# A change to a kernel

A Trainium2 kernel in raw Bass for eight cores. Each change is traced through the code before it is run; then its result is given, and at the end why.

## The inputs

From the reference program:

~~~python
D_MODEL = 4096
BATCH = 1
SEQ = 8192
DEPTH = 1
PLE_DIM = 256
HEAD_DIM = 64
ATTN_WIDTH = D_MODEL // 2
N_Q_HEADS = ATTN_WIDTH // HEAD_DIM
GQA_GROUP = 8
N_KV_HEADS = N_Q_HEADS // GQA_GROUP
KV_WIDTH = N_KV_HEADS * HEAD_DIM
WINDOW = 128
BLOCK = 128
POOL_WINDOWS = (2, 4, 8, 16)
N_POOL_GROUPS = 4
POOL_WIDTH = D_MODEL // 2
POOL_GROUP_DIM = POOL_WIDTH // N_POOL_GROUPS
IN_WIDTH = ATTN_WIDTH + 2 * KV_WIDTH + POOL_WIDTH + 2 * D_MODEL
D_FF = 11008
CONV_WIDTH = 3
RMS_EPS = 1e-6
MASK_VALUE = -1e30
kernel_name = "hybrid_swa_sink_pool_convffn_ple"
def setup_inputs(seed: int = 0) -> dict:
    key = jax.random.key(seed)
    ks = jax.random.split(key, 24)
    f32 = jnp.float32
    def w(k, shape, fan_in):
        return jax.random.normal(k, shape, f32) * (fan_in ** -0.5)
    def gain(k, n):
        return 1.0 + 0.05 * jax.random.normal(k, (DEPTH, n), f32)
    return {
        "x": jax.random.normal(ks[0], (BATCH, SEQ, D_MODEL), f32),
        "p": jax.random.normal(ks[1], (DEPTH, BATCH, SEQ, PLE_DIM), f32),
        "norm_mix_pre": gain(ks[2], D_MODEL),
        "w_in": w(ks[3], (DEPTH, D_MODEL, IN_WIDTH), D_MODEL),
        "attn_sinks": jax.random.normal(ks[4], (DEPTH, N_Q_HEADS), f32),
        "w_pool": w(ks[5], (DEPTH, N_POOL_GROUPS, POOL_GROUP_DIM, POOL_GROUP_DIM), POOL_GROUP_DIM),
        "pool_scale": 1.0 + 0.1 * jax.random.normal(ks[6], (DEPTH, POOL_WIDTH), f32),
        "w_branch_attn": w(ks[7], (DEPTH, ATTN_WIDTH, D_MODEL), ATTN_WIDTH),
        "w_branch_pool": w(ks[8], (DEPTH, POOL_WIDTH, D_MODEL), POOL_WIDTH),
        "w_out": w(ks[9], (DEPTH, D_MODEL, D_MODEL), D_MODEL),
        "norm_mix_post": gain(ks[10], D_MODEL),
        "norm_ffn_pre": gain(ks[11], D_MODEL),
        "w_up": w(ks[12], (DEPTH, D_MODEL, 2 * D_FF), D_MODEL),
        "conv_w": w(ks[13], (DEPTH, CONV_WIDTH, 2 * D_FF), CONV_WIDTH),
        "conv_b": 0.01 * jax.random.normal(ks[14], (DEPTH, 2 * D_FF), f32),
        "w_down": w(ks[15], (DEPTH, D_FF, D_MODEL), D_FF),
        "norm_ffn_post": gain(ks[16], D_MODEL),
        "norm_ple_gate": gain(ks[17], D_MODEL),
        "w_ple_gate": w(ks[18], (DEPTH, D_MODEL, D_MODEL), D_MODEL),
        "w_ple": w(ks[19], (DEPTH, PLE_DIM, D_MODEL), PLE_DIM),
        "norm_ple_post": gain(ks[20], D_MODEL),
    }
~~~

## The kernel

This version passes the check below. Parts that the changes do not touch are left out, as marked.

~~~python
import numpy as np
from contextlib import ExitStack
import concourse.bass as bass
import concourse.mybir as mybir
from concourse.bass_utils import run_bass_kernel_spmd
F32 = mybir.dt.float32
BF16 = mybir.dt.bfloat16
AF = mybir.ActivationFunctionType
ALU = mybir.AluOpType
D = 4096
NCH = 32
DFF = 11008
NFF = 86
TOK = 1024
NE = 1026
NP = 342
HALO = 134
NH = TOK + HALO
# ... lines 19 to 31 left out
NRES = 76
NDIR = 33
XP = 256
XROW = XP + TOK
NSTREAM = NFF - NRES
def kf(ks, f):
    return [(k, f) for k in ks]
K32 = list(range(32))
K16 = list(range(16))
def up_order():
    return list(range(NRES, NFF)) + list(range(NDIR)) + list(range(NDIR, NRES))
def down_order(g):
    fresh = list(range(NDIR, NRES))
    back = [32] + list(range(16, 32)) + list(range(16))
    stream = list(range(NRES, NFF))
    out = []
    if g == 0:
        out += fresh
        for i, k in enumerate(back):
            out.append(k)
            if i % 3 == 1 and stream:
                out.append(stream.pop(0))
    else:
        for i, k in enumerate(fresh + back):
            out.append(k)
            if i % 7 == 4 and stream:
# ... lines 58 to 64 stand in the diff
POS3 = {c: i for i, c in enumerate(P3)}
def plans():
    p = {}
    p["wk"] = kf(K32, 0) + kf(K32, 1)
    p["wu"] = sum((kf(K32, f) for f in range(16)), [])
    p["wq"] = sum((kf(K32, f) for f in range(16)), [])
    p["wga"] = sum((kf(K32, f) for f in range(32)), [])
    p["wgp"] = sum((kf(K32, f) for f in range(32)), [])
    p["wba"] = sum((kf(K16, f) for f in range(32)), [])
    p["wbp"] = sum((kf(K16, f) for f in range(32)), [])
    p["wpool"] = sum((kf(range(4), f) for f in range(16)), [])
    p["wout"] = [(k, f) for k in K32 for f in (0, 1)] + sum((kf(K32, f) for f in range(2, 32)), [])
    uo = up_order()
    p["wup"] = [(k, f) for k in P1 for f in (uo[0], NFF + uo[0])] + \
        sum((kf(K32, i) + kf(K32, NFF + i) for i in uo[1:]), [])
# ... lines 80 to 86 stand in the diff
BLOCKS = {"wdnh": 4, "wpl0": 6, "wpl": 2}
def nblocks(name):
    return BLOCKS.get(name, 8)
def slab_table():
    seq, at, pos = [], {}, {}
    def seg(key, name, n):
        at.setdefault(key, len(seq))
        p0 = pos.get(name, 0)
        pos[name] = p0 + n
        seq.extend((name, p0 + i) for i in range(n))
# ... lines 97 to 114 left out
        seg(("yp", f), "wbp", 2)
    seg(("o", 0), "wout", 8)
    for f in range(2, 32):
# ... lines 118 to 126 stand in the diff
        seg(("pg", f), "wg", 4)
        seg(("pl", f), "wpl", 1)
    at["end"] = len(seq)
    return seq, at
def GATE_ORDER(f):
    return ("ga", "ya", "gp", "yp") if f > 0 else ("ga", "gp", "yp", "ya")
def bank_table():
    out, n, alt = {}, [0, 0], [0]
    def put(key, p=None):
        if p is None:
# ... lines 137 to 139 left out
        out[key] = (p, n[p])
# ... lines 141 to 162 left out
    for j in range(NFF):
# ... lines 164 to 167 left out
SLABS, AT = slab_table()
GRP = bank_table()
def end_of(key):
    n = {"k": 4, "u": 4, "pw": 2, "q": 4, "ga": 4, "gp": 4, "ya": 2, "yp": 2, "pg": 4, "pl": 1, "dn": 22, "up": 8,
         "o": 4}[key[0]]
    if key in (("o", 0), ("o", 1)):
# ... lines 174 to 179 stand in the diff
        return None
    at_ = {2: 0, 4: 1, 7: 2, 10: 3, 12: 4, 15: 5, 18: 6, 20: 7, 23: 8}
    u = at_.get(12 * (f % 2) + t)
    return None if u is None else 9 * (f // 2 - 1) + u
UNITS = 72
def unit(n):
# ... lines 186 to 191 stand in the diff
    xs = list(range(8, 20)) + list(range(21, 27))
    ahead = [("x", i, s, ("pe", o0 + 8 + 5 * i)) for i, s in enumerate(xs)]
    chain = [("r", 10 + i, 28 + i, ("pe", u0)) for i in range(8)]
    free = []
    for i in range(19):
        if 2 <= i < 10:
            free.append((P1[i] % 8, ("x", i)))
        if i < 18:
            free.append((xs[i], ("h", i)))
        else:
            free += [(free[0][0], ("x", i)), (free[1][0], ("h", i))]
    late = [(w, i) for i in range(18, 32) for w in "rx"]
# ... lines 204 to 252 stand in the diff
    for n, (w, j) in enumerate(late):
        assert n < j
        beside.append((w, j, home[n], ("x", n)))
        if w == "r":
            home[j] = home[n]
    return ahead, chain, beside
# ... lines 259 to 264 stand in the diff
        put(("xh", c), c % 9)
    for c in range(30):
        put(("mg", c), c)
# ... lines 268 to 273 left out
    for k in down_order(0):
        if k < NDIR:
            put(("ah", k), k)
    for w, i, s, f in pass2_loads():
# ... lines 278 to 284 left out
def build_nc():
    nc = bass.Bass("TRN2", target_bir_lowering=False, dynamic_dma_scratch_size=4096)
    P = plans()
    uo = up_order()
    do = [down_order(g) for g in range(16)]
    def din(name, shape, dt=F32):
        return nc.dram_tensor(name, list(shape), dt, kind="ExternalInput").ap()
    def dscr(name, shape, dt=F32):
        return nc.dram_tensor(name, list(shape), dt, kind="Internal").ap()
    xT = din("xT", [NCH, 128, XROW])
    xhal_d = din("xhal", [128, 96])
    pT_in = din("pT", [2, 128, TOK])
    wd = {n: din(n, [len(b) // nblocks(n), 128, 128 * nblocks(n)]) for n, b in P.items()}
    wv_d = din("wv", [8, 128, 1024])
    gains_d = din("gains", [128, 6 * NCH])
# ... lines 300 to 309 left out
    R2_d = dscr("r2_scr", [NCH, 128, TOK])
# ... lines 311 to 314 left out
    st = ExitStack()
    with st:
        def sb(name, shape, dt):
            return st.enter_context(nc.sbuf_tensor("sb_" + name, list(shape), dt))
        def sem(name):
            return st.enter_context(nc.semaphore("s_" + name))
# ... lines 321 to 333 left out
        rstd_b = sb("rstd_b", [128, NH], F32)
# ... lines 335 to 337 left out
        ps = st.enter_context(nc.psum_tensor("ps", [128, 8, 512], F32))
        def av(off, n, dt):
            nb = n * (4 if dt == F32 else 2)
            assert off % 4 == 0 and nb % 4 == 0 and off + nb <= ARENA, (off, nb)
            v = arena[:, off // 2:(off + nb) // 2]
            return v.bitcast(F32) if dt == F32 else v
        def avs(off, count, n, dt):
            nb = n * (4 if dt == F32 else 2)
            return [av(off + i * nb, n, dt) for i in range(count)]
# ... lines 347 to 350 left out
        O_AT = SZ_H0
        at = avs(O_AT, 16, NE, BF16)
# ... lines 353 to 360 left out
        Et = avs(O_E, 3, 1024, BF16)
        Ex = av(O_E + 6144, 16, BF16)
        rt = avs(O_E + 6208, 2, 512, F32)
        nt = avs(O_E + 6208 + 4096, 2, 512, F32)
        O_SG = O_E + 6208 + 8192
        SGA = [av(O_T, NE, F32), av(O_V, NE, F32)]
        SGP = [av(O_SG, NE, F32), av(O_V + 4104, NE, F32)]
        MST = avs(O_E, 2, NE, BF16)
        mask = av(O_SG + 4104, 2048, BF16).rearrange("p (a b) -> p a b", a=2)
        atall = arena[:, O_AT // 2:O_AT // 2 + 16 * NE].rearrange("p (c n) -> p c n", c=16)
        xh = avs(O_AT, 9, NH, F32)
        sqh = avs(O_AT + 9 * NH * 4, 2, NH, F32)
        acch = av(O_AT + 11 * NH * 4, NH, F32)
        wvt = avs(O_AT + 55808, 8, 1024, BF16)
        vraw = avs(O_E, 5, 512, F32)
        kraw = av(O_E + 10240, NH, F32)
        ut = av(O_AT, NU, F32)
        su = avs(O_AT + NU * 4, 2, NU, F32)
        mx = avs(O_AT + 3 * NU * 4, 6, NE, BF16)
        merged = avs(0, NCH, NE, BF16)
        O_S = NCH * SZ_E
        slot1 = avs(O_S, 28, NE, F32)
# ... lines 383 to 385 left out
        sq1 = avs(O_S + 27 * SL, 2, TOK, BF16)
        h1p = avs(0, NCH, NE, BF16)
        h1 = [h1p[POS1[c]] for c in range(NCH)]
        h1all = arena[:, 0:NCH * NE].rearrange("p (c n) -> p c n", c=NCH)
        late1 = [av((8 + i) * SL, NE, F32) for i in range(8)]
        O_AH = NRES * 2048
        ah = avs(0, NRES, TOK, BF16)
        ug = avs(O_AH, 2, NE, F32)
        cv = avs(O_AH + 2 * SL, 2, TOK, F32)
        gact = avs(O_AH + 2 * SL + 8192, 2, TOK, BF16)
        aout = avs(O_AH + 2 * SL + 12288, 2, TOK, BF16)
        slot = avs(0, 45, TOK, F32)
        ring = avs(38 * 4096, 6, TOK, BF16)
# ... lines 399 to 408 stand in the diff
        r3slots, _ = pass3_slots()
        r3s = [slot[s] for s in r3slots]
        L1, L2, L3 = pass1_loads(), pass2_loads(), pass3_loads()
        X1 = {i: slot1[s] for part in L1 for w, i, s, f in part if w == "x"}
# ... lines 413 to 419 stand in the diff
        RR3.update({i: slot[s] for part in L3 for w, i, s, f in part if w == "r"})
        s_w = sems("slab_in", N_BF)
        s_wv = sems("wv_in", 4)
# ... lines 423 to 430 left out
        s_rst2 = sems("r2_out", 2)
        s_ao = sems("a_out", 2)
        s_ring = sems("ring_in", 6)
# ... lines 434 to 436 left out
        s_pe = sem("slab_used")
# ... lines 438 to 452 left out
        s_sig = sem("sigmoid_act")
        s_rcopy = sem("r_copy_act")
        s_rsq = sem("r_square_act")
        s_lastsq = sem("last_square_act")
# ... lines 457 to 469 left out
        s_x = sem("x_dve")
# ... lines 471 to 475 left out
        s_acc = sem("acc_dve")
        s_free = sems("set_read", 2)
        s_pair = sems("pair_read", 4)
        def s3(ap):
            return ap.rearrange("p (h n) -> p h n", h=3)
        def s2(ap):
            return ap.rearrange("p (h n) -> p h n", h=2)
        def set_done(e, key):
            p, n = GRP[key]
            e.wait_ge(s_free[p], n)
        def bank3(key):
            return 3 * GRP[key][0]
        def psum3(key, w=NP):
            return ps[:, bank3(key):bank3(key) + 3, 0:w]
        PAIR, npair = {}, [0, 0, 0, 0]
# ... lines 491 to 499 stand in the diff
        for f in range(3):
            put_pair(("p", f), 3)
# ... lines 502 to 504 left out
        def psum2(key):
            q = PAIR[key][0]
            return ps[:, 2 * q:2 * q + 2, :]
# ... lines 508 to 514 stand in the diff
        XST = {(p, i): (i % 10, 16 * (4 * (p - 2) + i // 10 - (i % 10 > 1) * (p - 2) + 1)) for p in (2, 3) for i in range(NCH)}
        LST = {c: (c % 4, 16 * (c // 4 + 1 + (c % 4 < 2))) for c in range(30)}
# ... lines 517 to 521 left out
        for n, i in enumerate(j for j in uo if not NDIR <= j < NRES):
# ... lines 523 to 526 left out
        def up_index(i):
            return uo.index(i)
        def tensor(t):
            def slab(s):
                t.wait_ge(s_w[s % N_BF], 16 * (s // N_BF + 1))
                return wbf[s % N_BF]
            def take(key):
                p, n = GRP[key]
# ... lines 535 to 537 left out
            def take_pair(key):
                q, n = PAIR[key]
                if n > 1:
                    t.wait_ge(s_pair[q], n - 1)
                return 2 * q
            def chunk(s0, ns, b0, npc, pw, rhs, before=None):
                for i in range(ns):
                    w = slab(s0 + i)
                    nb = nblocks(SLABS[s0 + i][0])
                    for q in range(nb):
                        k = 8 * i + q
                        if before is not None:
                            before(k)
                        for h in range(npc):
                            mm = t.matmul(out=ps[:, b0 + h, 0:pw], lhsT=w[:, q * 128:(q + 1) * 128], rhs=rhs(k, h),
                                          start=(k == 0), stop=(k == 8 * ns - 9 + nb))
                    mm.then_inc(s_pe, 1)
                    yield i
            def run(steps):
                for _ in steps:
                    pass
            def scores(n):
                p, tt, s = unit(n)
                j, b0 = p // 2, (3, 5)[n % 2]
# ... lines 562 to 617 left out
            def by_thirds(f, s0):
                for h in range(3):
# ... lines 620 to 622 left out
                    for i in range(4):
# ... lines 624 to 628 left out
                        if h == 2:
                            mm.then_inc(s_pe, 1)
# ... lines 631 to 634 left out
            for i in range(4):
                w = slab(i)
                for q in range(8):
# ... lines 638 to 642 left out
                    if q == 7:
                        mm.then_inc(s_pe, 1)
# ... lines 645 to 668 left out
            def pool_maps(gi, js=range(4)):
                t.wait_ge(s_mx, 4 * gi + 4)
                for j in js:
                    f = 4 * gi + j
                    b0 = take(("pw", f))
# ... lines 674 to 681 left out
                    if j % 2:
                        mm.then_inc(s_pe, 1)
                    else:
                        mm.then_inc(s_pepw, 1)
            for f in range(16):
# ... lines 687 to 690 left out
                b0 = take(("u", f))
# ... lines 692 to 705 left out
            def gate(s, f):
# ... lines 707 to 714 left out
                b0 = take((s, f))
# ... lines 716 to 730 left out
            for i in range(8):
# ... lines 732 to 742 left out
                mm.then_inc(s_pe, 1)
            for f in range(2, 32):
                b0 = take(("o", f))
                run(chunk(AT[("o", f)], 4, b0, 3, NP, lambda k, h: merged[k][:, h * NP:(h + 1) * NP]))
            t.wait_ge(s_acc, 31)
# ... lines 748 to 757 left out
            for i in range(8):
                w = slab(AT[("up", 0)] + i)
                for q in range(8):
# ... lines 761 to 764 left out
                    if n == 0:
                        t.wait_ge(s_x, j + 1)
# ... lines 767 to 769 left out
                    if q == 7:
                        mm.then_inc(s_pe, 1)
# ... lines 772 to 779 left out
                        mm.then_inc(s_pesq, 1)
            for j in range(1, NFF):
# ... lines 782 to 788 stand in the diff
                    t.wait_ge(s_free[1], GRP["total"][1])
                for pos, k in enumerate(do[g]):
                    if pos % 4 == 0:
                        w = slab(down_slab(g, pos))
                    if k >= NRES:
                        si = stream.index((g, k))
                        t.wait_ge(s_ring[si % 6], 16 * (si // 6 + 1))
                        a = ring[si % 6]
                    else:
                        a = ah[k]
                        if g == 0:
                            if k < NDIR:
                                landed(t, ("ah", k))
                            else:
                                t.wait_ge(s_prod, up_index(k) + 1)
                    for j in range(2):
                        if pos == 0:
                            bd[j] = take_pair(("d", 2 * g + j))
                        q = 2 * (pos % 4) + j
                        for h in range(2):
                            mm = t.matmul(out=ps[:, bd[j] + h, :], lhsT=w[:, q * 128:(q + 1) * 128],
# ... lines 810 to 815 stand in the diff
                mm = t.matmul(out=ps[:, h, :], lhsT=ones_f[:], rhs=acce[:, h * 512:(h + 1) * 512], start=True, stop=True)
            mm.then_inc(s_penorm, 1)
            t.wait_ge(s_sqrt, 4)
            for f in range(3):
                take_pair(("g", f))
            for i in range(12):
                w = slab(AT[("pg", 0)] + i)
                for q in range(8):
# ... lines 824 to 831 stand in the diff
                    if q == 7:
# ... lines 833 to 839 stand in the diff
                                          start=(n == 0), stop=(n == 31))
                        mm.then_inc(s_pesq, 1)
# ... lines 842 to 844 left out
            w = slab(AT[("pl", 0)])
            for f in range(3):
                b0 = take_pair(("p", f))
                for k in range(2):
                    q = 2 * f + k
                    for h in range(2):
                        mm = t.matmul(out=ps[:, b0 + h, :], lhsT=w[:, q * 128:(q + 1) * 128],
                                      rhs=pTt[k][:, h * 512:(h + 1) * 512], start=(k == 0), stop=(k == 1))
# ... lines 853 to 859 stand in the diff
            pair_done(t, ("p", 31))
            pair_done(t, ("g", 31))
            pair_done(t, ("p", 30))
            pair_done(t, ("g", 30))
# ... lines 864 to 866 left out
        def scalar(a):
            def sqrt(dst, src):
                return a.activation(out=dst, in_=src, func=AF.Sqrt, bias=epst[:])
            for c in range(NCH):
# ... lines 871 to 873 left out
                a.activation(out=sqh[c % 2] if c else acch, in_=xh[c % 9], func=AF.Square).then_inc(s_sq, 1)
            a.wait_ge(s_pe, 4)
            a.activation(out=s3(kraw), in_=ps[:, 3:6, 0:NHP], func=AF.Copy).then_inc(s_raw, 1)
            a.wait_ge(s_pev, 1)
            for n in (2, 3, 4, 0, 1):
                if n < 4:
                    raw = a.activation(out=vraw[n], in_=ps[:, V_BANK[n], :], func=AF.Copy)
                else:
                    a.activation(out=vraw[4][:, 0:256], in_=ps[:, V_BANK[4], 0:256], func=AF.Copy)
                    raw = a.activation(out=vraw[4][0:2, 256:512], in_=ps[0:2, V_BANK[4], 256:512], func=AF.Copy)
                raw.then_inc(s_raw, 1)
            a.wait_ge(s_hsum, 1)
            sqrt(s3(rstd_b[:, 0:NH]), ps[:, 0:3, 0:NHP]).then_inc(s_sqrt, 1)
# ... lines 887 to 893 left out
            for i in range(10):
# ... lines 895 to 897 left out
                a.activation(out=vt[i][0:m, 0:512].rearrange("p (j n) -> p j n", j=4)[:, :, 64:128],
                             in_=vraw[i // 2][0:m, 256 * (i % 2):256 * (i % 2) + 256].rearrange("p (j n) -> p j n", j=4),
                             func=AF.Copy, scale=rstdT[0:m, i:i + 1]).then_inc(s_v, 1)
            def pool_maps(gi, js=range(4)):
                for j in js:
# ... lines 903 to 905 left out
                    else:
                        a.wait_ge(s_pe, (AT[("pw", 3, j // 2)] if gi == 3 else AT[("pw", gi)] + j // 2) + 1)
# ... lines 908 to 915 left out
            def weights(n):
                p, tt, s = unit(n)
                b0 = (3, 5)[n % 2]
# ... lines 919 to 921 left out
                if tt < 4:
                    a.activation(out=s2(Et[n % 3]), in_=ps[:, b0:b0 + 2, :], func=AF.Exp, scale=0.125).then_inc(s_exp, 1)
                else:
                    a.activation(out=s2(Ex), in_=ps[:, b0:b0 + 2, 0:8], func=AF.Exp, scale=0.125).then_inc(s_exp, 1)
# ... lines 926 to 957 left out
            def gate(s, f):
# ... lines 959 to 964 left out
                if s[0] == "g":
# ... lines 966 to 970 left out
                    a.activation(out=dst, in_=dst, func=AF.Sigmoid).then_inc(s_sig, 1)
# ... lines 972 to 983 left out
            for f in range(32):
                a.wait_ge(s_pe, end_of(("o", f)))
                src = psum3(("o", f))
                if f < 30:
                    if f >= 8:
                        a.wait_ge(s_rst[f % 8], 16 * (f // 8))
                    a.activation(out=s3(rs1[f % 8]), in_=src, func=AF.Copy).then_inc(s_rcopy, 1)
                    halo1(f)
                if f >= 2:
                    a.wait_ge(s_acc, f - 1)
                sq = a.activation(out=s3(sqc if f else accs), in_=src, func=AF.Square)
                if f < 30:
                    sq.then_inc(s_free[GRP[("o", f)][0]], 1)
                    a.wait_ge(s_rcopy, f + 1)
                    a.dma_start(out=R1_d[f], in_=rs1[f % 8][:, 2:NE]).then_inc(s_rst[f % 8], 16)
                else:
                    sq.then_inc(s_lastsq, 1)
                    halo1(f).then_inc(s_rcopy, 1)
            a.wait_ge(s_penorm, 1)
            sqrt(s2(rpost[:, 2:NE]), ps[:, 6:8, :])
            sqrt(rpost[:, 0:2], ps[:, bank3(("o", 30)), 400:402]).then_inc(s_sqrt, 1)
            for i in range(NCH):
                c = P1[i]
                a.wait_ge(s_x, i + 1)
                a.activation(out=h1p[i][:, 2:NE], in_=X1[i][:, 2:NE], func=AF.Copy,
# ... lines 1009 to 1011 left out
                a.activation(out=sq1[i % 2], in_=X1[i][:, 2:NE], func=AF.Square).then_inc(s_h, 1)
# ... lines 1013 to 1015 left out
            sqrt(s2(rstd_b[:, 2:NE]), ps[:, 6:8, :])
            sqrt(rstd_b[:, 0:2], ps[:, bank3(("up", 0, 0)), 400:402]).then_inc(s_sqrt, 1)
            nst = [0]
            def store_a(j):
                i = uo[j]
                if not NDIR <= i < NRES:
# ... lines 1022 to 1033 left out
            for j in range(NFF):
                gelu(j)
                if j:
                    store_a(j - 1)
                if 3 <= j < 33:
                    store_x1(j - 3)
# ... lines 1040 to 1062 stand in the diff
                b, n = XST[(p, i)]
                if n > 16:
                    a.wait_ge(s_xst[b], n - 16)
                a.dma_start(out=dst, in_=src).then_inc(s_xst[b], 16)
            for i in range(NCH):
                c = P2[i]
                a.wait_ge(s_x, 32 + i + 1)
                a.activation(out=h2p[i], in_=X2[i], func=AF.Copy, scale=gains[:, 4, c:c + 1]).then_inc(s_h, 1)
                if i >= 2:
                    a.wait_ge(s_pesq, 32 + i - 1)
                a.activation(out=sq2[i % 2], in_=X2[i], func=AF.Square).then_inc(s_h, 1)
                store_x(2, i, x2_d[c], X2[i])
            a.wait_ge(s_pesq, 64)
# ... lines 1076 to 1082 stand in the diff
                    a.wait_ge(s_acc, 62 + f - 1)
                a.activation(out=sqf if f else accf, in_=r3s[f % 8], func=AF.Square).then_inc(s_rsq, 1)
                if f < 24:
                    a.dma_start(out=R3_d[f], in_=r3s[f % 8]).then_inc(s_rst[f % 8], 16)
# ... lines 1087 to 1094 left out
            sqrt(s2(rstd_b[:, 0:TOK]), ps[:, 0:2, :]).then_inc(s_sqrt, 1)
            for i in range(NCH):
                a.wait_ge(s_x, 64 + i + 1)
# ... lines 1098 to 1100 left out
        def vector(v):
# ... lines 1102 to 1106 left out
            def accumulate(acc, sq, n):
                v.tensor_tensor(out=acc, in0=acc, in1=sq, op=ALU.add).then_inc(s_acc, 1)
                v.wait_ge(s_acc, n)
            def recip(w):
                return v.reciprocal(out=rstd_b[:, 0:w], in_=rstd_b[:, 0:w])
# ... lines 1112 to 1115 left out
            for c in range(NCH):
# ... lines 1117 to 1137 left out
            v.wait_ge(s_pe, 8)
# ... lines 1139 to 1141 left out
            for f in range(16):
                gi = f // 4
                v.wait_ge(s_pe, end_of(("u", f)))
# ... lines 1145 to 1156 left out
                if f >= 6:
                    v.wait_ge(s_pe, AT[("pw", (f - 6) // 4)] + 2)
# ... lines 1159 to 1189 left out
            def third(f, h, last, dst):
                if h < 2:
                    v.wait_ge(s_third, 2 * f + h + 1)
                else:
                    v.wait_ge(s_pe, last)
                v.tensor_tensor(out=dst[:, h * NP:(h + 1) * NP], in0=ps[:, (3 * f + h) % 2, 0:NP],
                                in1=rstd_b[:, EO + h * NP:EO + (h + 1) * NP], op=ALU.mult).then_inc(s_qf, 1)
# ... lines 1197 to 1204 left out
            def gate(s, f):
# ... lines 1206 to 1220 left out
                v.wait_ge(s_pe, end_of((s, f)))
# ... lines 1222 to 1226 left out
                v.wait_ge(s_sig, sig_n[("ga" if s == "ya" else "gp", f)])
# ... lines 1228 to 1243 left out
            for f in range(1, 32):
# ... lines 1245 to 1248 left out
                else:
                    v.wait_ge(s_lastsq, f - 29)
# ... lines 1251 to 1258 left out
            for i in range(NCH):
                c = P1[i]
                landed(v, ("x1", i))
                if i < 2:
                    residual(c, s3(X1[i]), psum3(("o", c)), 1, s3(rpost)).then_inc(s_x, 1)
# ... lines 1264 to 1268 left out
                residual(c, X1[i][:, 2:NE], RR1[i][:, 2:NE], 1, rpost[:, 2:NE]).then_inc(s_x, 1)
# ... lines 1270 to 1272 left out
            def conv(j, val):
# ... lines 1274 to 1276 left out
                v.wait_ge(s_pe, end_of(("up", j)) - (0 if val or j == 0 else 4))
# ... lines 1278 to 1280 left out
                v.tensor_tensor(out=s3(u), in0=psum3(("up", j, val)), in1=s3(rstd_b[:, 0:NE]),
# ... lines 1282 to 1287 left out
                link(v.scalar_tensor_tensor(out=d, in0=u[:, 1:1 + TOK], scalar=convp[:, f, 1:2], in1=d, op0=ALU.mult,
                                            op1=ALU.add))
                v.scalar_tensor_tensor(out=d, in0=u[:, 0:TOK], scalar=convp[:, f, 0:1], in1=d, op0=ALU.mult,
                                       op1=ALU.add).then_inc(s_conv_done, 1)
                if val:
                    v.wait_ge(s_conv_done, 2 * j + 2)
                    v.wait_ge(s_gelu, j + 1)
                    if NDIR <= i < NRES:
                        dst = ah[i]
# ... lines 1297 to 1303 left out
            out_no = {i: n for n, i in enumerate(x for x in uo if not NDIR <= x < NRES)}
# ... lines 1305 to 1309 left out
            for j in range(NFF):
# ... lines 1311 to 1314 left out
                    conv(j, val)
                if 2 <= j < 32:
                    again(j - 2)
# ... lines 1318 to 1335 stand in the diff
                    landed(v, ("r2", i))
                residual(c, X2[i], RR2[i], 3, rstd_b[:, 0:TOK]).then_inc(s_x, 1)
            v.wait_ge(s_sqrt, 5)
            recip(TOK).then_inc(s_rstd, 1)
# ... lines 1340 to 1348 stand in the diff
                    v.wait_ge(s_pepl, f + 1)
                else:
                    v.wait_ge(s_pe, AT[("pl", max(f, 3))] + 1 if f >= 3 else AT[("pl", 0)] + 1)
                v.wait_ge(s_sig, 64 + f + 1)
                if f >= 8:
                    b, n = R3ST[f - 8]
                    v.wait_ge(s_rst[b], n)
                else:
# ... lines 1357 to 1373 stand in the diff
                ple_square(f - 1)
            ple_square(31)
            v.wait_ge(s_sqrt, 6)
            recip(TOK).then_inc(s_rstd, 1)
            v.wait_ge(s_rstd, 6)
            for i in range(NCH):
# ... lines 1380 to 1382 left out
                residual(P3[i], X3[i], RR3[i], 5, rstd_b[:, 0:TOK]).then_inc(s_x, 1)
        def gpsimd(g):
            def fetch(s):
                name, idx = SLABS[s]
                if s >= N_BF:
                    g.wait_ge(s_pe, s - N_BF + 1)
# ... lines 1389 to 1397 left out
            for s in range(8, AT[("up", 0)] + N_BF):
# ... lines 1399 to 1409 left out
            g.wait_ge(s_rcopy, 32)
# ... lines 1411 to 1420 left out
            g.wait_ge(s_x, 18)
            g.tensor_tensor(out=h1all[:, 16:32, 0:2], in0=xc2[:, 16:32, :],
                            in1=gpos[:, 16:32].unsqueeze(2).broadcast_to([128, 16, 2]), op=ALU.mult).then_inc(s_halo, 1)
# ... lines 1424 to 1429 stand in the diff
                fetch(s)
        def sync(y):
            def load_x(c):
# ... lines 1433 to 1437 left out
            for c in range(NCH):
# ... lines 1439 to 1455 left out
            for c in range(30):
                if c == 0:
                    y.wait_ge(s_pe, AT[("ya", 30)])
                y.wait_ge(s_mst[c % 2], 16 * (c // 2 + 1))
                y.dma_start(out=merged[c], in_=mg_d[c]).then_inc(s_in[LAND[("mg", c)][0]], 16)
            def put(key, dst, src):
                y.dma_start(out=dst, in_=src).then_inc(s_in[LAND[key][0]], 16)
            for part in L1:
                for w, i, s, (kind, n) in part:
                    if kind == "pe":
                        y.wait_ge(s_pe, n)
                    elif kind == "x":
                        y.wait_ge(s_x, n + 1)
# ... lines 1469 to 1472 left out
                    if w == "r":
                        if part is not L1[1]:
                            assert 18 <= i
                        y.wait_ge(s_rst[P1[i] % 8], 16 * (P1[i] // 8 + 1))
                        put(("r1", i), RR1[i][:, 2:NE], R1_d[P1[i]])
                    elif i < 2:
# ... lines 1479 to 1482 left out
            for c in range(30):
# ... lines 1484 to 1486 left out
                    y.wait_ge(s_lx, c - 3)
                put(("lx", c), slot1[c % 4][:, 2:NE], xT[c][:, XP:XROW])
# ... lines 1489 to 1494 stand in the diff
                    return
                g, k = stream[n]
                ringpos[0] += 1
# ... lines 1498 to 1505 stand in the diff
            for k in do[0]:
                if k >= NRES:
                    load_stream()
                elif k < NDIR:
                    stored_a(y, k)
                    put(("ah", k), ah[k], a_d[k])
            for n in range(ringpos[0], len(stream) - 10):
                load_stream()
            def load2(w, i, s, f):
                kind, n = f
                if kind == "pe":
                    y.wait_ge(s_pe, n)
                elif kind == "x":
                    y.wait_ge(s_x, 32 + n + 1)
# ... lines 1520 to 1522 left out
                c = P2[i]
                if w == "r":
                    y.wait_ge(s_rst2[c % 2], 16 * (c // 2 + 1))
                    put(("r2", i), RR2[i], R2_d[c])
                else:
                    b, m = LST[c] if c < 30 else (c - 30, 16)
                    y.wait_ge(s_lst[b], m)
# ... lines 1530 to 1538 stand in the diff
                load_stream()
            for load in L2[n2:]:
                load2(*load)
            ahead, chain, beside = L3
            y.wait_ge(s_h, 128)
            for w, i, s, (kind, n) in ahead:
                if kind == "x":
                    x_stored(y, 2, n)
                else:
                    y.wait_ge(s_x, 32 + n + 1)
# ... lines 1549 to 1558 stand in the diff
                    y.wait_ge(s_rst[b], m)
                    put(("r3", i), RR3[i], R3_d[c])
                else:
                    x_stored(y, 2, POS2[c])
# ... lines 1563 to 1565 left out
        block = st.enter_context(nc.Block())
# ... lines 1567 to 1572 left out
def _pack(w, seq, nb=8):
    kk, n = w.shape
    wb = w.reshape(kk // 128, 128, n // 128, 128)
    ks = np.array([k for k, _ in seq])
    fs = np.array([f for _, f in seq])
    out = np.empty((len(seq) // nb, 128, nb, 128), np.float32)
    for s in range(len(seq) // nb):
        out[s] = wb[ks[s * nb:s * nb + nb], :, fs[s * nb:s * nb + nb], :].transpose(1, 0, 2)
    return out.reshape(len(seq) // nb, 128, nb * 128)
# ... lines 1582 to 1594 left out
def make_in_maps(inp, cores=range(N_CORES)):
    f = lambda a: np.ascontiguousarray(np.asarray(a, dtype=np.float32))
    P = plans()
# ... lines 1598 to 1612 left out
    shared = dict(
# ... lines 1614 to 1619 left out
        wdnh=_pack(f(inp["w_down"])[0], P["wdnh"], 4), wg=_pack(f(inp["w_ple_gate"])[0], P["wg"]),
# ... lines 1621 to 1625 left out
    for c in cores:
# ... lines 1627 to 1633 left out
        pos = np.arange(c * TOK - 2, c * TOK + 16)
# ... lines 1635 to 1648 left out
~~~

## The check

Each version is built for the chip and then run in the instruction-level simulator with its race detector on. The run must end, and the outputs must be finite and agree with the reference within bounds. A version can fail by a data race, a semaphore race, a deadlock, NaN or inf, wrong values, a read of memory that it has not written, or a refusal by the build. The simulator fills memory that was never written with NaN and refuses most reads of bytes that still belong to an earlier tile.

## Change 1, to the kernel above

~~~diff
--- before.py
+++ after.py
@@ -58,7 +58,7 @@
                 out.append(stream.pop(0))
     return out + stream
 P1 = [30, 31] + list(range(22, 30)) + list(range(22))
-P2 = [30, 31, 28, 29] + list(range(28))
+P2 = list(range(28, 32)) + list(range(28))
 P3 = list(range(24, 32)) + list(range(24))
 POS1 = {c: i for i, c in enumerate(P1)}
 POS2 = {c: i for i, c in enumerate(P2)}
@@ -80,7 +80,7 @@
     dn = [[(k, 2 * g + j) for k in down_order(g) for j in (0, 1)] for g in range(16)]
     p["wdn"] = sum((b[:168] for b in dn), [])
     p["wdnh"] = sum((b[168:] for b in dn), [])
-    p["wg"] = [(k, f) for k in P2 for f in (0, 1, 2)] + sum((kf(K32, f) for f in range(3, 32)), [])
+    p["wg"] = [(k, f) for k in P2 for f in (0, 1, 2)] + sum((kf(P2, f) for f in range(3, 32)), [])
     p["wpl0"] = [(k, f) for f in range(3) for k in (0, 1)]
     p["wpl"] = [(k, f) for f in range(3, 32) for k in (0, 1)]
     return p
@@ -118,9 +118,13 @@
         seg(("o", f), "wout", 4)
     for j in range(NFF):
         seg(("up", j), "wup", 8)
-    for g in range(16):
+    for g in range(14):
         seg(("dn", g), "wdn", 21)
         seg(("dnh", g), "wdnh", 1)
+    at[("dn", 14)] = at[("dn", 15)] = len(seq)
+    for i in range(21):
+        seq.extend([("wdn", 14 * 21 + i), ("wdn", 15 * 21 + i)])
+    seq.extend([("wdnh", 14), ("wdnh", 15)])
     seg(("pg", 0), "wg", 12)
     seg(("pl", 0), "wpl0", 1)
     for f in range(3, 32):
@@ -174,6 +178,8 @@
         return AT[("o", 0)] + 8
     if key == ("pg", 0):
         return AT[key] + 12
+    if key[0] == "dn" and key[1] >= 14:
+        return AT[key] + 44
     return AT[key] + n
 def third_unit(f, t):
     if f < 2:
@@ -186,6 +192,8 @@
     u = n % 9
     return n // 9, u // 2, (u % 2 if u < 8 else None)
 def down_slab(g, pos):
+    if g >= 14:
+        return AT[("dn", g)] + 2 * (pos // 4) + g - 14
     return AT[("dn", g)] + pos // 4
 def pass1_loads():
     o0, u0 = AT[("o", 0)], AT[("up", 0)]
@@ -204,49 +212,48 @@
     beside = [(w, i, s, f) for (w, i), (s, f) in zip(late, free)]
     return ahead, chain, beside
 def pass2_loads():
-    g15 = down_order(15)
-    end = AT[("pg", 0)]
+    order = down_order(15)
     def dies(s):
-        return ("pe", down_slab(15, max(g15.index(2 * s), g15.index(2 * s + 1))) + 1)
-    dying = [(s, dies(s)) for s in list(range(17, 38)) + [16]]
-    want = [("x", i) for i in range(4)] + [(w, i) for i in range(4, 13) for w in "xr"]
-    out = [(w, i, s, f) for (w, i), (s, f) in zip(want, dying)]
-    out.append(("r", 13, 8, dies(8)))
-    out.append(("x", 13, 38, ("pe", end)))
+        return down_slab(15, max(order.index(2 * s), order.index(2 * s + 1))) + 1
+    dying = sorted(range(38), key=dies)
+    want = [("x", i) for i in range(4)] + [(w, i) for i in range(4, 21) for w in "rx"]
+    out = [(w, i, s, ("pe", dies(s))) for (w, i), s in zip(want, dying)]
     home = {(w, i): s for w, i, s, f in out}
-    free = sorted([(i + 4, home[("x", i)], ("st", i)) for i in range(14)] + [(i, home[("r", i)], ("x", i)) for i in range(4, 13)])
-    n = 0
-    for i in range(14, 32):
+    free = [(i + 4, home[("x", i)], ("st", i)) for i in range(21)] + \
+        [(i, home[("r", i)], ("x", i)) for i in range(5, 21, 2)]
+    for i in range(21, 32):
         for w in "rx":
-            if w == "r" and i <= 20:
-                out.append((w, i, i - 5, dies(i - 5)))
-                continue
+            free.sort()
             key, s, f = free.pop(0)
             assert key < i, (key, i)
             out.append((w, i, s, f))
-            free = sorted(free + [(i + (4 if w == "x" else 0), s, ("st" if w == "x" else "x", i))])
+            if w == "x":
+                free.append((i + 4, s, ("st", i)))
+            elif i % 2:
+                free.append((i, s, ("x", i)))
     return out
+def h2_homes():
+    r = {i: s for w, i, s, f in pass2_loads() if w == "r"}
+    return [43, 44] + [r[2 * m] for m in range(2, 16)]
 def last_tenants():
-    return {s: (w, i) for w, i, s, f in pass2_loads()}
+    return {s: (w, i) for w, i, s, f in pass2_loads() if s not in h2_homes()}
 def pass3_slots():
     t = last_tenants()
-    order = sorted(range(16, 39), key=lambda s: t[s][1] + (4 if t[s][0] == "x" else 0))
+    order = sorted(t, key=lambda s: t[s][1] + (4 if t[s][0] == "x" else 0))
     return order[:8], order[8:]
 def pass3_loads():
     rs, xs = pass3_slots()
     t = last_tenants()
     ahead = [("x", i, s, t[s]) for i, s in enumerate(xs)]
     nx = len(ahead)
-    dead = list(range(16))
-    chain = [("r", i, dead.pop(0), None) for i in range(8, nx)]
+    dead = [(s, ("pe", AT[("pg", 31)] + (2 * m + 1) // 8 + 1)) for m, s in enumerate(h2_homes())]
+    chain = [("r", i) + dead.pop(0) for i in range(8, nx)]
     i = nx
     while len(dead) >= 2:
-        chain += [("r", i, dead.pop(0), None), ("x", i, dead.pop(0), None)]
+        chain += [("r", i) + dead.pop(0), ("x", i) + dead.pop(0)]
         i += 1
     late = [(w, j) for j in range(i, 32) for w in "rx"]
-    if dead:
-        chain.append((late[0][0], late[0][1], dead.pop(0), None))
-        late = late[1:]
+    assert not dead
     home = {j: s for w, j, s, f in chain if w == "r"}
     home.update({j: rs[P3[j] % 8] for j in range(8)})
     beside = []
@@ -259,6 +266,7 @@
 def landings():
     n, out = {}, {}
     def put(key, b):
+        b = b if b < 40 else b - 5
         n[b] = n.get(b, 0) + 1
         out[key] = (b, 16 * n[b])
     for c in range(NCH):
@@ -399,10 +407,10 @@
         sqe = slot[41]
         acce = slot[42]
         r2s = slot[43:45]
-        h2p = avs(0, NCH, TOK, BF16)
-        h2 = [h2p[POS2[c]] for c in range(NCH)]
+        h2p = [av(4096 * h2_homes()[i // 2] + 2048 * (i % 2), TOK, BF16) for i in range(NCH)]
         sq2 = avs(41 * 4096, 2, TOK, BF16)
-        SG = [slot[43], slot[44], slot[39]]
+        SG = [slot[38], slot[39]]
+        sqlast = [slot[41], slot[38], slot[39], slot[40]]
         sqf = slot[41]
         accf = slot[42]
         pTt = avs(40 * 4096, 2, TOK, BF16)
@@ -413,7 +421,7 @@
         RR1 = {i: rs1[P1[i] % 8] for i in range(2, 10)}
         RR1.update({i: (late1[s - 28] if s >= 28 else slot1[s]) for part in L1 for w, i, s, f in part if w == "r"})
         X2 = {i: slot[s] for w, i, s, f in L2 if w == "x"}
-        RR2 = {2: r2s[0], 3: r2s[1]}
+        RR2 = {0: r2s[0]}
         RR2.update({i: slot[s] for w, i, s, f in L2 if w == "r"})
         X3 = {i: slot[s] for part in L3 for w, i, s, f in part if w == "x"}
         RR3 = {i: r3s[P3[i] % 8] for i in range(8)}
@@ -491,9 +499,9 @@
         def put_pair(key, q):
             npair[q] += 1
             PAIR[key] = (q, npair[q])
-        for f in range(30):
+        for f in range(29):
             put_pair(("d", f), f % 4)
-        for f in (30, 31):
+        for f in (29, 30, 31):
             PAIR[("d", f)] = (f % 4, npair[f % 4] + 1)
         for f in range(3):
             put_pair(("g", f), f)
@@ -508,7 +516,7 @@
         def pair_done(e, key):
             q, n = PAIR[key]
             e.wait_ge(s_pair[q], n)
-        stream = [(g, k) for g in range(16) for k in do[g] if k >= NRES]
+        stream = [(g, k) for g in range(15) for k in do[g] if k >= NRES]
         def landed(e, key):
             b, n = LAND[key]
             e.wait_ge(s_in[b], n)
@@ -782,7 +790,7 @@
                 for v in range(2):
                     b0 = take(("up", j, v))
                     run(chunk(AT[("up", j)] + 4 * v, 4, b0, 3, NP, lambda k, h: h1[k][:, h * NP:(h + 1) * NP]))
-            for g in range(16):
+            for g in range(14):
                 bd = [0, 0]
                 if g == 0:
                     t.wait_ge(s_free[0], GRP["total"][0])
@@ -810,6 +818,26 @@
                                           rhs=a[:, h * 512:(h + 1) * 512], start=(pos == 0), stop=(pos == NFF - 1))
                     if pos % 4 == 3 or pos == NFF - 1:
                         mm.then_inc(s_pe, 1)
+            bd = [None] * 4
+            for i in range(22):
+                for gg in (14, 15):
+                    w = slab(down_slab(gg, 4 * i))
+                    for q, k in enumerate(do[14][4 * i:4 * i + 4]):
+                        pos = 4 * i + q
+                        if k >= NRES:
+                            si = stream.index((14, k))
+                            t.wait_ge(s_ring[si % 6], 16 * (si // 6 + 1))
+                            a = ring[si % 6]
+                        else:
+                            a = ah[k]
+                        for j in range(2):
+                            f = 2 * gg + j
+                            if pos == 0:
+                                bd[f - 28] = take_pair(("d", f))
+                            for h in range(2):
+                                mm = t.matmul(out=ps[:, bd[f - 28] + h, :], lhsT=w[:, (2 * q + j) * 128:(2 * q + j + 1) * 128],
+                                              rhs=a[:, h * 512:(h + 1) * 512], start=(pos == 0), stop=(pos == NFF - 1))
+                    mm.then_inc(s_pe, 1)
             t.wait_ge(s_acc, 62)
             pair_done(t, ("d", 28))
             for h in range(2):
@@ -824,8 +852,8 @@
                     n, f = (8 * i + q) // 3, (8 * i + q) % 3
                     if f == 0:
                         t.wait_ge(s_h, 64 + 2 * n + 1)
-                    if n == 0 and f == 2:
-                        t.wait_ge(s_x, 33)
+                    if n == 0 and f > 0:
+                        t.wait_ge(s_x, 33 + f)
                     for h in range(2):
                         mm = t.matmul(out=ps[:, 2 * f + h, :], lhsT=w[:, q * 128:(q + 1) * 128],
                                       rhs=h2p[n][:, h * 512:(h + 1) * 512], start=(n == 0), stop=(n == 31))
@@ -833,7 +861,7 @@
                         mm.then_inc(s_pe, 1)
                     if f == 2:
                         if n == 0:
-                            t.wait_ge(s_x, 34)
+                            t.wait_ge(s_x, 36)
                         t.wait_ge(s_h, 64 + 2 * n + 2)
                         for h in range(2):
                             mm = t.matmul(out=ps[:, 6 + h, :], lhsT=ones_b[:], rhs=sq2[n % 2][:, h * 512:(h + 1) * 512],
@@ -853,7 +881,7 @@
                 mm.then_inc(s_pe if f == 2 else s_pepl, 1)
             for f in range(3, 32):
                 b0 = take_pair(("g", f))
-                run(chunk(AT[("pg", f)], 4, b0, 2, 512, lambda k, h: h2[k][:, h * 512:(h + 1) * 512]))
+                run(chunk(AT[("pg", f)], 4, b0, 2, 512, lambda k, h: h2p[k][:, h * 512:(h + 1) * 512]))
                 b0 = take_pair(("p", f))
                 run(chunk(AT[("pl", f)], 1, b0, 2, 512, lambda k, h: pTt[k][:, h * 512:(h + 1) * 512]))
             t.wait_ge(s_acc, 93)
@@ -1040,23 +1068,24 @@
             store_a(NFF - 1)
             for q in range(2):
                 a.wait_ge(s_ao[q], 16 * ((NFF - NRES + NDIR + 1 - q) // 2))
-            for f in range(32):
+            for f in range(28):
                 a.wait_ge(s_pe, end_of(("dn", f // 2)))
                 src = psum2(("d", f))
-                if f < 30:
-                    if f >= 2:
-                        a.wait_ge(s_rst2[f % 2], 16 * (f // 2))
-                    a.activation(out=s2(r2s[f % 2]), in_=src, func=AF.Copy).then_inc(s_rcopy, 1)
+                if f >= 2:
+                    a.wait_ge(s_rst2[f % 2], 16 * (f // 2))
+                a.activation(out=s2(r2s[f % 2]), in_=src, func=AF.Copy).then_inc(s_rcopy, 1)
                 if f >= 2:
                     a.wait_ge(s_acc, 31 + f - 1)
-                sq = a.activation(out=s2(sqe if f else acce), in_=src, func=AF.Square)
-                if f < 30:
-                    sq.then_inc(s_pair[PAIR[("d", f)][0]], 1)
-                else:
-                    sq.then_inc(s_lastsq, 1)
-                if f < 28:
-                    a.wait_ge(s_rcopy, 32 + f + 1)
-                    a.dma_start(out=R2_d[f], in_=r2s[f % 2]).then_inc(s_rst2[f % 2], 16)
+                a.activation(out=s2(sqe if f else acce), in_=src, func=AF.Square).then_inc(s_pair[PAIR[("d", f)][0]], 1)
+                a.wait_ge(s_rcopy, 32 + f + 1)
+                a.dma_start(out=R2_d[f], in_=r2s[f % 2]).then_inc(s_rst2[f % 2], 16)
+            a.wait_ge(s_pe, end_of(("dn", 14)))
+            a.wait_ge(s_acc, 31 + 27)
+            for f in range(28, 32):
+                a.activation(out=s2(sqlast[f - 28]), in_=psum2(("d", f)), func=AF.Square).then_inc(s_lastsq, 1)
+            for q in range(2):
+                a.wait_ge(s_rst2[q], 16 * 14)
+            a.activation(out=s2(r2s[0]), in_=psum2(("d", 28)), func=AF.Copy).then_inc(s_pair[PAIR[("d", 28)][0]], 1)
             a.wait_ge(s_penorm, 2)
             sqrt(s2(rstd_b[:, 0:TOK]), ps[:, 0:2, :]).then_inc(s_sqrt, 1)
             def store_x(p, i, dst, src):
@@ -1076,7 +1105,7 @@
             sqrt(s2(rstd_b[:, 0:TOK]), ps[:, 6:8, :]).then_inc(s_sqrt, 1)
             def sigmoid(f):
                 pair_done(a, ("g", f))
-                a.activation(out=SG[f % 3], in_=SG[f % 3], func=AF.Sigmoid).then_inc(s_sig, 1)
+                a.activation(out=SG[f % 2], in_=SG[f % 2], func=AF.Sigmoid).then_inc(s_sig, 1)
             def square3(f):
                 pair_done(a, ("p", f))
                 if f >= 2:
@@ -1318,18 +1347,18 @@
             for f in range(1, 32):
                 if f == 1:
                     pair_done(v, ("d", 0))
-                if f < 30:
+                if f < 28:
                     pair_done(v, ("d", f))
                 else:
-                    v.wait_ge(s_lastsq, f - 27)
-                accumulate(acce, sqe, 31 + f)
+                    v.wait_ge(s_lastsq, f - 25)
+                accumulate(acce, sqe if f < 28 else sqlast[f - 28], 31 + f)
             v.wait_ge(s_sqrt, 4)
             recip(TOK).then_inc(s_rstd, 1)
             v.wait_ge(s_rstd, 4)
             for i in range(NCH):
                 c = P2[i]
                 landed(v, ("x2", i))
-                if i < 2:
+                if 1 <= i < 4:
                     residual(c, s2(X2[i]), psum2(("d", c)), 3, s2(rstd_b[:, 0:TOK])).then_inc(s_x, 1)
                     continue
                 if i >= 4:
@@ -1340,9 +1369,9 @@
             v.wait_ge(s_rstd, 5)
             def ple_gate(f):
                 v.wait_ge(s_pe, end_of(("pg", f)) if f >= 3 else AT[("pg", 0)] + 12)
-                if f >= 3:
-                    pair_done(v, ("p", f - 3))
-                v.tensor_tensor(out=s2(SG[f % 3]), in0=psum2(("g", f)), in1=s2(rstd_b[:, 0:TOK]),
+                if f >= 2:
+                    pair_done(v, ("p", f - 2))
+                v.tensor_tensor(out=s2(SG[f % 2]), in0=psum2(("g", f)), in1=s2(rstd_b[:, 0:TOK]),
                                 op=ALU.mult).then_inc(s_pair[PAIR[("g", f)][0]], 1)
             def ple_prod(f):
                 if f < 2:
@@ -1357,17 +1386,18 @@
                     w, i = last_tenants()[r3slots[f]]
                     if w == "x":
                         x_stored(v, 2, i)
-                v.tensor_tensor(out=s2(r3s[f % 8]), in0=s2(SG[f % 3]), in1=psum2(("p", f)),
+                v.tensor_tensor(out=s2(r3s[f % 8]), in0=s2(SG[f % 2]), in1=psum2(("p", f)),
                                 op=ALU.mult).then_inc(s_pair[PAIR[("p", f)][0]], 1)
-            for f in range(3):
-                ple_gate(f)
             def ple_square(f):
                 v.wait_ge(s_rsq, f + 1)
                 accumulate(accf, sqf, 62 + f)
-            for f in range(3):
-                ple_prod(f)
-                if f == 2:
-                    ple_square(1)
+            ple_gate(0)
+            ple_gate(1)
+            ple_prod(0)
+            ple_gate(2)
+            ple_prod(1)
+            ple_prod(2)
+            ple_square(1)
             for f in range(3, 32):
                 ple_gate(f)
                 ple_prod(f)
@@ -1424,6 +1454,7 @@
             for s in range(AT[("up", 0)] + N_BF, AT[("pg", 0)] + 4):
                 fetch(s)
             g.wait_ge(s_pe, AT[("pg", 0)])
+            g.wait_ge(s_acc, 62)
             for q in range(2):
                 g.dma_start(out=pTt[q], in_=pT_in[q]).then_inc(s_p[q], 16)
             for s in range(AT[("pg", 0)] + 4, len(SLABS)):
@@ -1489,6 +1520,9 @@
                 y.wait_ge(s_rst[c % 8], 16 * (c // 8 + 1))
                 put(("lr", c), slot1[4 + c % 4][:, 2:NE], R1_d[c])
             ringpos = [0]
+            def streamed(n):
+                g, k = stream[n]
+                return down_slab(15 if g == 14 else g, do[g].index(k)) + 1
             def load_stream():
                 n = ringpos[0]
                 if n >= len(stream):
@@ -1498,8 +1532,7 @@
                 if g == 0:
                     stored_a(y, k)
                 if n >= 6:
-                    g0, k0 = stream[n - 6]
-                    y.wait_ge(s_pe, down_slab(g0, do[g0].index(k0)) + 1)
+                    y.wait_ge(s_pe, streamed(n - 6))
                 y.dma_start(out=ring[n % 6], in_=a_d[k]).then_inc(s_ring[n % 6], 16)
             y.wait_ge(s_pe, AT[("dn", 0)])
             y.wait_ge(s_prod, NFF)
@@ -1530,9 +1563,7 @@
                     put(("x2", i), X2[i], x1_d[c])
             n2 = 0
             for n in range(len(stream) - 10, len(stream)):
-                g, k = stream[n]
-                g0, k0 = stream[n - 6]
-                freed = down_slab(g0, do[g0].index(k0)) + 1
+                freed = streamed(n - 6)
                 while n2 < len(L2) and L2[n2][3][0] == "pe" and L2[n2][3][1] < freed:
                     load2(*L2[n2])
                     n2 += 1
@@ -1549,10 +1580,11 @@
                 y.wait_ge(s_pe, AT[("pg", 3 + i)])
                 x_stored(y, 2, POS2[P3[i]])
                 put(("x3", i), X3[i], x2_d[P3[i]])
-            y.wait_ge(s_pe, len(SLABS))
-            for w, i, s, f in chain + beside:
-                if f is not None:
-                    y.wait_ge(s_x, 64 + f[1] + 1)
+            for w, i, s, (kind, n) in chain + beside:
+                if kind == "pe":
+                    y.wait_ge(s_pe, n)
+                else:
+                    y.wait_ge(s_x, 64 + n + 1)
                 c = P3[i]
                 if w == "r":
                     b, m = R3ST[c]
~~~

### Trace

Step 1. Hunks in order.
- P2 becomes 28,29,30,31,0..27, and "wg" columns f>=3 follow P2.
- Slabs of down groups 14 and 15 alternate; `end_of` and `down_slab` follow.
- `pass2_loads`, `h2_homes`, `last_tenants` and `pass3_loads` re-home slots 0..37, 43 and 44; `landings` maps b>=40 to b-5.
- h2p moves into the homes. SG shrinks to slots 38, 39; sqlast is 41, 38, 39, 40; RR2[0] is r2s[0].
- PAIR d29 loses its count; stream covers 15 groups.
- PE: joint loop for 14/15, new s_x waits, h2 becomes h2p.
- ACT: 28 evacuations, four last squares, one copy of d28; SG[f%2].
- DVE: lastsq indices, residuals 1..3 from PSUM, reordered gates and products.
- Pool waits s_acc 62 before pTt. Sync: `streamed`, chain waits.

Step 2. Slabs. After 14 groups the next wdn index is 294 = 14*21, matching `14 * 21 + i`. With base A = AT[("dn",14)], pair i sits at A+2i and A+2i+1; i=21 gives A+42 and A+43, the wdnh slabs (4 blocks, two k by two j). The last trip takes do[14][84:86], so q reaches 1 and (2q+j) reaches 3, inside the slab. One `mm.then_inc(s_pe, 1)` per slab gives 44, equal to `AT[key] + 44`. pg 0 still begins at A+44.

Step 3. Does a ring buffer get reloaded before group 15 reads it? `streamed` gives the g=15 slab plus 1, and the stream has 150 entries. Entry 146 waits for entry 140: position 5, slab A+3, value A+4. Both groups have then read it. L2 loads with values below A+4 go first (slot 17 dies at A+2), and PE reaches A+2 with earlier ring entries already loaded. The waits of the two sides form no cycle.

Step 4. Pass 2 homes by hand. Death order is 17..36, 16, 37, 8..15, 0..7: 38 slots against 4+34 wants. So x0..x3 get 17..20, r4 21, x4 22, r5 23, ..., r12 16, x12 37, r13 8, ..., r20 6, x20 7. From 21 on: r21 17, x21 18, r22 23, x22 19, r23 20, x23 27, r24 22, x24 24, ..., r30 37, x30 0, r31 9, x31 11. The largest key is 18 against i=31, so the assert holds. Homes are 43, 44, 21, 25, 29, 33, 16, 10, 14, 2, 6, 23, 22, 28, 32, 37, all distinct; even r slots never return to `free`.

Step 5. Does writing h2p destroy an unread r? h2p[4] and h2p[5] overwrite r4; ACT first waits `s_x, 32 + i + 1`, which is 37, after residual 4. h2p[0], h2p[1] overwrite RR2[0] after s_x 33. h2p[2] uses slot 44, whose store of f=27 closed at `a.wait_ge(s_rst2[q], 16 * 14)` (14 stores per parity).

Step 6. Last squares. Slots 38..40 are the ring, and ACT waits for s_pe A+44, after every ring read. Slot 41 is sqe, covered by s_acc 58, the accumulate of f=27. Pass 1 left s_lastsq at 2, so `f - 25` gives 3..6 for f=28..31. Pool now waits s_acc 62 before pTt lands in slot 40, after the fourth square is read. Down fetches precede that wait, so PE is not starved of them.

Step 7. Pair counts. Pair 0 receives d0..d24 (7), and the d28 copy makes 8, equal to PAIR d28. Is RR2[0] visible to DVE? The copy increments s_pair, PE waits `pair_done(t, ("d", 28))`, s_penorm releases the ACT sqrt, and DVE waits s_sqrt 4: a semaphore chain. Pairs 1..3 stay at 7. d29..d31 need 7 each and get it from d25..d27.

Step 8. g1 has n=8 and its take asks for only 7, met before d29 is consumed. Is bank 2 overwritten early? `t.wait_ge(s_x, 33 + f)` gives 34 for f=1, after residual 1 (c=29), and 35 for f=2, after c=30. Banks 6, 7 wait for 36, after c=31. g0 goes into banks 0, 1 after s_sqrt 4. The residuals need nothing from these matmuls, so the waits cannot lock.

Step 9. SG with two buffers. gate(2) rewrites SG[0] after `pair_done(v, ("p", f - 2))`, the increment of prod 0, which had waited for sigmoid 0. Order: gate0, gate1, prod0, gate2, prod1, prod2. PE issues p0 before needing any product, and p1 needs prod0 only. square3(2) needs s_acc 63 from ple_square(1), after prod2; prod2 needs sigmoid 2, which needs gate2. The ACT loop joining them is left out; the printed waits form no cycle if sigmoid f precedes square f.

Step 10. Weights of pg. wg columns 3..31 follow P2, and `h2p[k]` is the k-th P2 chunk, so row and operand match; the first twelve slabs already use n in P2 order.

Step 11. Pass 3. Non-home slots number 24: 8 for r3s, 16 for x0..x15. The `ahead` loop covers all 16, since its body holds the put. Chain takes r8..r15, then (r,x) 16..19, using all 16 homes; `assert not dead` holds. Late has 24 entries, home[0..23] exists by then (home[20] is set at n=0), and n<j. Does a chain load overwrite h2p still in use? Home m waits AT[("pg",31)] + (2m+1)//8 + 1, the last slab of the last gate reading it. For m=15 that is +4. An `("x", n)` wait gives s_x 64+n+1, after RR3[n] is read.

Step 12. Landing indices 43 and 44 become 38 and 39, and pass 2 slots stop at 37, so those semaphores are not shared there. The length of s_in is left out and settles nothing here. x store waits of kind "st" in load2 are also left out; the kind itself is unchanged.

Step 13. No fault stands. The riskiest access is the g1/g2 write over d29/d30, closed by `t.wait_ge(s_x, 33 + f)`; next is h2p in the r homes, closed by the s_x wait before each activation and the pg 31 count. The forecast is that the version should pass, with some doubt left for the unseen lines.

Verdict before the run: it passes the check (chance of passing: 85 in 100).

### Result

The version passed the check. It also gave the right result on a Trainium2 chip.

## Why change 1 passed

A near version failed with a data race:

~~~text
RaceCondition: Single-core race (core 0)
WRITE(sb_arena) without proper synchronization with prior op READ(sb_arena) that updates s_r2_out1 to 224, but this WRITE only waited on s_r2_out1 >= 208. The prior op is SDMA packets on HWDGE queue of Activation (qActDynamicHW) engines 0,1,2,3,4,5,6,7,8,9,10,11,12,13,14,15 (#162 on engine 0).
Prior Instruction I-46004 : ACT DMACopy out=[dt.float32@r2_scr_set+3538944:[[1024, 128], [1, 1024]]] in=[dt.float32@sb_arena_set+45056:[[46080, 128], [1, 1024]]] queue=qActDynamicHW mode=Copy oob_is_err=True cce_op=AluOpType.bypass single_packet=False ant_dge_precooked=True  update:S[s_r2_out1]+=16
[cut]
~~~

From that version to this one:

~~~diff
--- before.py
+++ after.py
@@ -1084,5 +1084,6 @@
             for f in range(28, 32):
                 a.activation(out=s2(sqlast[f - 28]), in_=psum2(("d", f)), func=AF.Square).then_inc(s_lastsq, 1)
-            a.wait_ge(s_rst2[0], 16 * 14)
+            for q in range(2):
+                a.wait_ge(s_rst2[q], 16 * 14)
             a.activation(out=s2(r2s[0]), in_=psum2(("d", 28)), func=AF.Copy).then_inc(s_pair[PAIR[("d", 28)][0]], 1)
             a.wait_ge(s_penorm, 2)
~~~

The tightest place is slot 44. `h2_homes` begins `[43, 44]`, so `h2p[2]` and `h2p[3]` lie where `r2s[1]` was. The ACT DMA that stores f=27 may still be reading `r2s[1]`, because a DMA issued on a queue need not have finished when later ACT instructions write. Its completion count shows that it has.

The parity-1 stores are f=1, 3, ..., 27, fourteen in all, so the last brings the semaphore to 16*14 = 224. At f=27 the loop waits only for `16 * (f // 2)` = 208. The line `for q in range(2):` with `a.wait_ge(s_rst2[q], 16 * 14)` supplies the missing wait, before any h2p write on ACT.

The near version waited for q=0 alone. Its message fits: s_r2_out1 at 224 against 208, DRAM offset 3538944 = 27*131072 (f=27), and arena offset 45056 = 44*1024 (slot 44). The writer is not printed; likely it is the `h2p[2]` activation.

In the kernel before the change, the f=29 copy into `r2s[1]` waited for 16*(29//2) = 224. The rule comes from the message and from the Trainium skill's DMA page: the full completion count is what shows that the data has moved. The chip run also gave the right result.

The trace in hindsight. Step 5 decided it: it names slot 44, the f=27 store and the 16*14 wait.

Step 4 is false: "17..36, 16, 37, 8..15". Slots 8, 16 and 37 all die in position slab 12 (last positions 51, 49, 48), and the stable sort gives 8, 16, 37, then 9..15. Hence "r12 16, x12 37, r13 8" should be 8, 16, 37. "r30 37" should be 16, and r28 takes 37. The homes are 43, 44, 21, 25, 29, 33, 8, 10, 14, 2, 6, 23, 22, 28, 37, 16: still sixteen distinct slots, and the largest key is still 18, so the conclusion stands.

Steps 9 and 12 leaned on left-out lines (the ACT loop, the `s_in` length, the "st" waits); the pass settles those doubts for this run.

To carry over. When a change drops later rounds of a double buffer and gives its slots new tenants, check for each parity that the last outgoing DMA's full count is waited for before the first new write.
